# Transformer block: differential attention, gated convolution, gated feed-forward

A Trainium2 kernel in Tile, and a series of changes to it. Each change is traced through the code, then its result is given.

The kernel runs one list of weight units: each is loaded by DMA, split into a rounded high part and a remainder, and multiplied on TensorE in three float32r products, with ScalarE, VectorE and, in some units, an accumulating DMA doing the splitting. The input and output projections use plain accumulation in PSUM, while the feed-forward blocks after the first and the down passes form seven products from sums of operand blocks and gather them in eight banks, four in `acc` and four in `aux`. Epilogues are generators that `resume` steps in the order in which `start` appended them, so their instructions fall between those of the units. Rotating tags hold the weights (`raw`, `wb`), the split activations (`lhi`, `llo`) and the sums (`sum0` to `sum3`). The framework derives the semaphores from the order of accesses in the code, and a tile takes a slot at its first write.

## The inputs

The reference program's inputs, by name, type and shape:

~~~text
x: float32 [1, 256, 2048]
norm1_g: float32 [1, 2048]
w_in: float32 [1, 2048, 5120]
q_norm_g: float32 [1, 128]
k_norm_g: float32 [1, 128]
lambda_q1: float32 [1, 128]
lambda_k1: float32 [1, 128]
lambda_q2: float32 [1, 128]
lambda_k2: float32 [1, 128]
subln_g: float32 [1, 256]
conv_w: float32 [1, 31, 1, 1024]
conv_b: float32 [1, 1024]
conv_ln_g: float32 [1, 1024]
conv_ln_b: float32 [1, 1024]
w_out: float32 [1, 2048, 2048]
norm2_g: float32 [1, 2048]
w_gate: float32 [1, 2048, 5632]
w_up: float32 [1, 2048, 5632]
w_down: float32 [1, 5632, 2048]
~~~

## The kernel

This version passes the check below. Parts that the changes do not touch are left out, as marked.

~~~python
import math
from collections import deque
from contextlib import ExitStack
import numpy as np
import concourse.bass as bass
import concourse.tile as tile
from concourse import mybir
from concourse.masks import make_identity
from concourse._compat import with_exitstack
F32 = mybir.dt.float32
F32R = mybir.dt.float32r
AF = mybir.ActivationFunctionType
ALU = mybir.AluOpType
AX = mybir.AxisListType
P = 128
D = 2048
S = 256
NM = S // P
CHUNK = 64
H = 4
DH = 128
E = 2 * DH
CC = 1024
NCT = CC // P
W = 31
FF = 5632
KD = D // P
N = 512
LINE = 128
EPS = 1e-6
LN_EPS = 1e-5
LAMBDA_INIT = 0.8 - 0.6 * math.exp(0.0)
THETA = 10000.0
MASKED = -3.0e38
ROWS = (("norm1_g", "g1", KD), ("norm2_g", "g2", KD), ("subln_g", "sg", 2),
        ("conv_b", "cb", NCT), ("conv_ln_g", "lg", NCT), ("conv_ln_b", "lb", NCT))
VECS = ("q_norm_g", "k_norm_g", "lambda_q1", "lambda_k1", "lambda_q2", "lambda_k2")
NR = sum(n for _, _, n in ROWS)
AT = {key: sum(n for _, _, n in ROWS[:i]) for i, (_, key, _) in enumerate(ROWS)}
NK = 2
WARM = 17
XLOADS = {0: range(0, 1), 1: range(1, 4), 3: range(4, 8), 5: range(8, 12), 7: range(12, 16)}
XSQUARES = 4
XWHOLE = 40
FIRST_CUTS = (1, 1)
OPENING = KD // NK + 1
CONV_TILES = 2
AHEAD = 2
RAW_BUFS = 5
AUX = 4
LAG = (3, 2, 6)
HL_BUFS = 3
KTILE_US = 1.30
TAP_US = 0.396
CHAIN_US = 0.127
LO_US = 0.568
FGROUPS = (4, 4, 3)
HK = KD // 2
NS = 4
REST = [k for k in range(KD) if k % HK >= NS]
TWOS = [tuple(REST[i : i + 2]) for i in range(0, len(REST), 2)]
BY_DMA = dict(g=TWOS[:2], u=TWOS[1::2])
ORDER = "sggsggsuusuu"
FIRST_ORDER = "gsggsgsuusuu"
HD = N // P
NDS = (4, 4, 2)
DORDERS = {4: (ORDER, ORDER), 3: ("gguusggsuu", "gggsgsuuuu")}
DOWN_BY_DMA = {4: (dict(g=(1,), u=(1, 3)), dict(g=(0, 1), u=(1, 3))), 3: (dict(g=(), u=()),) * 2}
Q1, Q6, Q7, Q5, Q2, Q4, Q3, QX = range(8)
PRODUCTS = ((Q6, 5, 1), (Q7, 6, 2), (Q5, 4, 3), (Q4, 3, 0), (Q1, 0, 5), (Q2, 1, 6), (Q3, 2, 4))
SUMMED = 4
HI_AHEAD, LO_AHEAD = 3, 2
PAIR_AHEAD = 6
FIRSTS = [sum(FGROUPS[: g + 1]) for g in range(len(FGROUPS))]
def rope_constants():
    inv = np.float32(THETA) ** (-np.arange(0, DH, 2, dtype=np.float32) / np.float32(DH))
    ang = np.arange(S, dtype=np.float32)[:, None] * inv[None, :].astype(np.float32)
    c, s = np.cos(ang), np.sin(ang)
    return np.ascontiguousarray(
        np.stack([np.concatenate([c, c], -1), np.concatenate([-s, s], -1)], 1).astype(np.float32)
    )
def w_in_columns():
    q, k, v, a, g = (np.arange(1024) + 1024 * i for i in range(5))
    c = CONV_TILES * P
    conv = [part[i : i + c] for i in range(0, CC, c) for part in (g, a)]
    return np.concatenate([*conv, k[:N], q[:N], k[N:], q[N:], v])
@with_exitstack
def tile_block(
# ... lines 89 to 91 left out
):
    nc = tc.nc
    PSUM = bass.MemoryType.PSUM
    act, dve, pool, pe, sp = nc.scalar, nc.vector, nc.gpsimd, nc.tensor, nc.sync
    const = ctx.enter_context(tc.tile_pool(name="const", bufs=1))
    lhs = ctx.enter_context(tc.tile_pool(name="lhs", bufs=KD // 2))
    wp = ctx.enter_context(tc.tile_pool(name="wp", bufs=4))
    early = ctx.enter_context(tc.tile_pool(name="early", bufs=2))
    prestack = ExitStack()
    pre = prestack.enter_context(tc.tile_pool(name="pre", bufs=2))
    small = prestack.enter_context(tc.tile_pool(name="small", bufs=4))
    acc_ps = ctx.enter_context(tc.tile_pool(name="acc", bufs=4, space=PSUM))
    aux_ps = ctx.enter_context(tc.tile_pool(name="aux", bufs=AUX, space=PSUM))
    h = [pre.tile([P, D], F32, tag=f"h{m}", name=f"h{m}", bufs=1) for m in range(NM)]
    away = ctx.enter_context(tc.tile_pool(name="away", bufs=1, space=bass.MemoryType.DRAM))
    hd = [away.tile([P, D], F32, tag=f"hd{m}", name=f"hd{m}") for m in range(NM)]
    ident = const.tile([P, P], F32, tag="ident", name="ident")
    make_identity(nc, ident)
    neghalf = const.tile([P, 8], F32, tag="neghalf", name="neghalf")
    pool.memset(neghalf, -0.5)
    def warm_up(n):
        warm = aux_ps.tile([P, N], F32, tag="aux", name="ps_warm")
        for _ in range(n):
            pe.transpose(warm[:, :P], ident, ident)
    warm_up(WARM)
    cols = const.tile([P, NR], F32, tag="cols", name="cols")
    act.dma_start(out=cols, in_=gains)
    act.copy(small.tile([P, 8], F32, tag="rsq", name="first"), neghalf)
    def col(key, k):
        return cols[:, AT[key] + k : AT[key] + k + 1]
    cw = pre.tile([P, LINE * 2], F32, tag="cw", name="cw", bufs=1)[:, : NCT * W].rearrange("p (c w) -> p c w", c=NCT)
    gcs = {}
    neg_lam = const.tile([P, 1], F32, tag="neg_lam", name="neg_lam")
    rt = pre.tile([P, NM, 2, DH], F32, tag="vb", name="rt")
    gb = pre.tile([P, 2, DH], F32, tag="att", name="gb", bufs=4)
    lamv = pre.tile([P, 4, DH], F32, tag="vc", name="lamv")
    def late_loads():
        sp.dma_start(out=cw.rearrange("p c w -> p (c w)"), in_=conv_w)
        for t, v in ((gb, vecs[:2]), (lamv, vecs[2:])):
            sp.dma_start(out=t, in_=v.rearrange("(o v) d -> o v d", o=1).to_broadcast(list(t.shape)))
        sp.dma_start(out=rt, in_=rope.rearrange("(m p) c d -> p m c d", p=P))
    def late_constants():
# ... lines 134 to 140 left out
        for i, key in enumerate("qk"):
            for m in range(NM):
                t = pre.tile([P, 2, DH], F32, tag=f"gcs{key}{m}", name=f"gcs{key}{m}", bufs=1)
# ... lines 144 to 147 left out
        lp = pre.tile([P, 2, DH], F32, tag="att", name="lp", bufs=4)
# ... lines 149 to 152 left out
    ls = const.tile([P, 2], F32, tag="ls", name="ls")
    def negative_lambda():
        le = const.tile([P, 2], F32, tag="le", name="le")
        act.activation(le, ls, AF.Exp)
        pool.tensor_tensor(neg_lam, le[:, 1:2], le[:, 0:1], ALU.subtract)
        pool.tensor_scalar(neg_lam, neg_lam, 1.0, -LAMBDA_INIT, ALU.mult, ALU.add)
    def rsqrt_mean(dst, ss, n, eps):
        k = dst.shape[-1]
        t = small.tile([P, 8], F32, tag="rsq", name="rsq")
        pool.tensor_scalar(t[:, :k], ss, 1.0 / n, eps, ALU.mult, ALU.add)
        pool.tensor_tensor(dst, t[:, :k], neghalf[:, :k], ALU.pow)
    halves = {}
    def lhs_pair(pfx, k):
        if k % 2 == 0:
            halves[pfx] = lhs_two(pfx, k)
        return tuple(t[:, k % 2, :] for t in halves[pfx])
    def lhs_two(pfx, k):
        return tuple(lhs.tile([P, 2, S], F32R, tag=f"l{x}", name=f"{pfx}{x}{k}") for x in ("hi", "lo"))
    def split_scaled(pair, src, scale):
        hi, lo = pair
        act.activation(hi, src, AF.Copy, scale=scale)
        dve.scalar_tensor_tensor(lo, src, scale, hi.bitcast(F32), ALU.mult, ALU.subtract)
    running = []
    def start(gen):
        running.append(gen)
    def resume():
        chunks_done[0] += 1
        for g in list(running):
            if next(g, StopIteration) is StopIteration:
                running.remove(g)
    def lag(n):
        for _ in range(n):
            yield
    held = [0]
    def room(n, hold=0):
        while held[0] + n > AUX:
            yield
        held[0] += hold
    side = []
    credit = [0.0]
    turn = [0]
    def spend(us):
        credit[0] -= us
    def run_side():
        credit[0] = min(credit[0] + KTILE_US, KTILE_US)
        while side and credit[0] > 0:
            side_step()
    def side_step():
        two = side[:2]
        turn[0] += 1
        q = two[turn[0] % len(two)]
        spend(TAP_US if len(two) > 1 else TAP_US + CHAIN_US)
        q.popleft()()
        if not q:
            side.remove(q)
    chunks = []
    before = {}
    def block(w, cols, ks, xs, done=None, bkey=None, first=True, last=True, spare=False, cuts=()):
        ks = list(ks)
        cols = [(cols, N)] if isinstance(cols, int) else cols
# ... lines 213 to 224 left out
    def load_chunk(c):
        view = lambda t: t.rearrange("p (k n) -> p k n", n=c["width"])[:, : c["nk"]]
        c["view"] = view
        if c.get("spare_raw"):
            c["raw"] = view(early.tile([P, 4 * N], F32, tag="wb", name="raw")[:, : NK * N])
        else:
            c["raw"] = view(wp.tile([P, NK * N], F32, tag="raw", name="raw", bufs=RAW_BUFS))
        o = 0
        rows = c["w"].rearrange("(k p) n -> p k n", p=P)
        for col, n in c["cols"]:
            sp.dma_start(out=c["raw"][:, :, o : o + n], in_=rows[:, c["rows"], col : col + n])
            o += n
    def round_chunk(c):
        c["hi"] = c["view"](wp.tile([P, NK * N], F32R, tag="whi", name="whi", bufs=HL_BUFS))
        act.copy(c["hi"], c["raw"])
        if c["by_dma"]:
            c["lo"] = c["view"](wp.tile([P, NK * N], F32R, tag="wlo", name="wlo", bufs=HL_BUFS))
            act.activation(c["lo"], c["raw"], AF.Copy, scale=-1.0)
            pool.dma_start(out=c["lo"], in_=c["raw"].bitcast(F32R), accum_op=ALU.add)
    def split_chunk(c):
        if not c["by_dma"]:
            c["lo"] = c["view"](wp.tile([P, NK * N], F32R, tag="wlo", name="wlo", bufs=HL_BUFS))
            dve.tensor_tensor(c["lo"], c["raw"], c["hi"].bitcast(F32), ALU.subtract)
            spend(LO_US * c["nk"] * c["width"] / N)
    def operand(xs, k):
        while (pair := xs(k)) is None:
            while side:
                side_step()
            resume()
        return pair
    accs = {}
    def multiply(c):
        hi, lo = c["hi"], c["lo"]
        key = c["bkey"]
        if c["first"]:
            if c["spare"]:
# ... lines 261 to 263 left out
                accs[key] = [aux_ps.tile([P, N], F32, tag="aux", name="acc") for _ in range(NM)]
            else:
                accs[key] = [acc_ps.tile([P, N], F32, tag="acc", name="acc") for _ in range(NM)]
# ... lines 267 to 269 left out
        def first_half(m, j):
            ms = slice(m * P, (m + 1) * P)
            xhi, xlo = operand(c["xs"], c["k0"] + j)
            pe.matmul(ps[m], xhi[:, ms], hi[:, j, :], start=c["first"] and j == 0, stop=False)
            pe.matmul(ps[m], xlo[:, ms], hi[:, j, :], start=False, stop=False)
        def second_half(m, j):
            ms = slice(m * P, (m + 1) * P)
            xhi, _ = operand(c["xs"], c["k0"] + j)
            pe.matmul(ps[m], xhi[:, ms], lo[:, j, :], start=False, stop=c["last"] and j == nk - 1)
        if c is chunks[-1]:
            for m in range(NM):
                for half in (first_half, second_half):
                    for j in range(nk):
                        half(m, j)
        else:
            for j in range(nk):
                for m in range(NM):
# ... lines 287 to 295 left out
            start(c["done"](ps))
    def run_chunks():
        n = len(chunks)
        i = j = p = 0
        behind = [k for k in range(n) if chunks[k].get("kind") == "s"][NS]
        for t in range(n):
            hi_lead, lo_lead = lead(t)
            while j < min(i, t + 1 + lo_lead):
                chunks[j]["split"](chunks[j])
                j += 1
            while p < min(n, t + 1 + PAIR_AHEAD):
                if chunks[p].get("kind") == "s":
                    if p < behind and p > t + hi_lead:
                        break
                    load_pair(chunks[p])
                p += 1
            while i < min(n, t + 1 + hi_lead):
                if i in before:
                    before[i]()
                chunks[i]["load"](chunks[i])
                chunks[i]["round"](chunks[i])
                i += 1
                if hi_lead == lo_lead:
                    chunks[j]["split"](chunks[j])
                    j += 1
            while j < min(n, t + 1 + lo_lead):
                chunks[j]["split"](chunks[j])
                j += 1
            chunks[t]["multiply"](chunks[t])
            if chunks[t].get("prompt") and chunks[t]["done"]:
                resume()
        while running:
            resume()
    xT = {}
    rstd1 = [const.tile([P, 1], F32, tag=f"rstd1_{m}", name=f"rstd1_{m}") for m in range(NM)]
    def square_sum(src, accum, **kw):
        junk = pre.tile([P, N], F32, tag="junk", name="junk", bufs=1)
        act.activation(junk[:, : src.shape[-1]], src, AF.Square, accum_out=accum, **kw)
    qkT = {key: pre.tile([P, 2 * H, S], F32, tag=f"{key}T", name=f"{key}T", bufs=1) for key in "qk"}
    def x_load(ks):
        half = qkT["qk"[ks[0] // 8]]
        sp.dma_start(out=half[:, ks[0] % 8 : ks[-1] % 8 + 1, :], in_=xt[:, ks[0] : ks[-1] + 1, :])
    def x_split(ks):
        for k in ks:
            xT[k] = lhs_pair("x", k)
            split_scaled(xT[k], qkT["qk"[k // 8]][:, k % 8, :], col("g1", k))
    def x_square(n):
        part = lambda i: qkT["qk"[i // 2]][:, i % 2 * XSQUARES : (i % 2 + 1) * XSQUARES, :]
        act.activation(part(n), part(n), AF.Square)
        if n:
            dve.tensor_tensor(part(0), part(0), part(n), ALU.add)
    def x_norm():
        for n in range(KD // XSQUARES):
# ... lines 349 to 357 left out
        ps = aux_ps.tile([P, N], F32, tag="aux", name="ps_n")
# ... lines 359 to 361 left out
        ss = small.tile([P, NM], F32, tag="ss1", name="ss1")
# ... lines 363 to 369 left out
    NB = N // P
    HN = N // 2
    UP = NB * (S + W - 1)
    upad = [pre.tile([P, -(-UP // LINE) * LINE], F32, tag=f"upad{b}", name=f"upad{b}", bufs=1)[:, :UP].rearrange(
# ... lines 374 to 376 left out
    y = pre.tile([P, NCT, S], F32, tag="y", name="y", bufs=1)
    def glu_done(c0, nct, ps):
# ... lines 379 to 383 left out
        for m in range(NM):
            sig.append(pre.tile([P, HN], F32, tag="p1", name="sig"))
# ... lines 386 to 388 left out
        for m in range(NM):
            u = pre.tile([P, HN], F32, tag="wt", name="u", bufs=4)
# ... lines 391 to 395 left out
        pt = aux_ps.tile([P, 2, S], F32, tag="aux", name="ps_u")
# ... lines 397 to 406 left out
    def tap(k, ct):
        src = upad[ct // NB][:, ct % NB, k : k + S]
        wk = cw[:, ct, k : k + 1]
        dve.scalar_tensor_tensor(y[:, ct, :], src, wk, y[:, ct, :], ALU.mult, ALU.add)
        if k == W - 1:
            tapped[ct // NB] += 1
            if tapped[ct // NB] == NB:
                start(conv_back(ct // NB))
    tapped = [0, 0]
    ytok = {}
    stats = [small.tile([P, 2, dve.BN_STATS_DIM], F32, tag=f"stats{m}", name=f"stats{m}", bufs=1) for m in range(NM)]
    mixc = {}
    mixa = {}
    def conv_back(b):
# ... lines 421 to 423 left out
        for m in range(NM):
            pt = aux_ps.tile([P, N], F32, tag="aux", name="ps_y")
# ... lines 426 to 441 left out
        act.activation(small.tile([P, 8], F32, tag="rsq", name="first"), neghalf, AF.Silu)
        mv = small.tile([P, NM, 2], F32, tag="mv", name="mv")
        for m in range(NM):
            dve.bn_aggr(mv[:, m, :], stats[m].rearrange("p a b -> p (a b)"))
        lnr = small.tile([P, NM], F32, tag="lnr", name="lnr")
        rsqrt_mean(lnr, mv[:, :, 1], 1.0, LN_EPS)
        lnb = small.tile([P, NM], F32, tag="lnb", name="lnb")
# ... lines 449 to 455 left out
        for b in range(2):
            for t in range(NB // 2):
                yield from room(1)
                pt = aux_ps.tile([P, 2, S], F32, tag="aux", name="ps_ln")
# ... lines 460 to 463 left out
                for j in range(2):
                    ct = b * NB + 2 * t + j
                    z = pre.tile([P, S], F32, tag="p1", name="z")
                    act.activation(z, pt[:, j, :], AF.Silu, bias=col("lb", ct), scale=col("lg", ct))
                    hi = pre.tile([P, S], F32R, tag="mchi", name=f"mchi{ct}", bufs=NCT)
                    lo = pre.tile([P, S], F32R, tag="mclo", name=f"mclo{ct}", bufs=NCT)
# ... lines 470 to 474 left out
    v_sb = [pre.tile([P, H * E], F32, tag=f"v{m}", name=f"v{m}", bufs=1) for m in range(NM)]
# ... lines 476 to 489 left out
    def qk_rows(key, b, m, ps):
        G = N // DH
        spend(1.65)
        ss = small.tile([P, G], F32, tag="ssq", name="ssq")
        for j in range(G):
            square_sum(ps[:, j * DH : (j + 1) * DH], ss[:, j : j + 1], scale=rstd1[m])
        f = small.tile([P, G], F32, tag="fq", name="fq")
        rsqrt_mean(f, ss, DH, EPS)
        pool.tensor_scalar(f, f, rstd1[m], 0.0, ALU.mult, ALU.add)
        yield from lag(LAG[0])
        qn = pre.tile([P, G, DH], F32, tag="va", name="qn")
        for j in range(G):
            act.activation(qn[:, j, :], ps[:, j * DH : (j + 1) * DH], AF.Copy, scale=f[:, j : j + 1])
        yield from lag(LAG[1])
        t1 = pre.tile([P, G, DH], F32, tag="vb", name="t1")
        t2 = pre.tile([P, G, DH], F32, tag="vc", name="t2")
        tab = gcs[key, m]
        hd = DH // 2
        bc = lambda ap, n: ap.unsqueeze(1).to_broadcast([P, G, n])
        dve.tensor_tensor(t1, qn, bc(tab[:, 0, :], DH), ALU.mult)
        dve.tensor_tensor(t2[:, :, :hd], qn[:, :, hd:], bc(tab[:, 1, :hd], hd), ALU.mult)
        dve.tensor_tensor(t2[:, :, hd:], qn[:, :, :hd], bc(tab[:, 1, hd:], hd), ALU.mult)
        dve.tensor_tensor(t1, t1, t2, ALU.add)
        yield from lag(LAG[2])
        yield from room(1)
        pt = aux_ps.tile([P, G, P], F32, tag="aux", name="ps_qk")
        for j in range(G):
            pe.transpose(pt[:, j, :], t1[:, j, :], ident)
        act.copy(qkT[key][:, b * G : (b + 1) * G, m * P : (m + 1) * P], pt)
        placed.add((key, b, m))
    wTs = {}
    def attend_scores(hd):
        scs = []
        yield
        yield from room(2, 2)
        for m in range(NM):
            L = (m + 1) * P
            sc = aux_ps.tile([P, 2, S], F32, tag="aux", name="ps_s")
            for c in range(2):
                g = 2 * hd + c
                pe.matmul(sc[:, c, :L], qkT["q"][:, g, m * P : (m + 1) * P], qkT["k"][:, g, :L],
                          start=True, stop=True)
            scs.append(sc)
        yield from lag(2)
        nmxs, prs, sms = [], [], []
        for m in range(NM):
            L = (m + 1) * P
            sc = scs[m]
            dve.memset(sc[:CHUNK, :, L - CHUNK : L], MASKED)
            nmx = small.tile([P, 2], F32, tag="nmx", name="nmx")
            dve.tensor_reduce(nmx, sc[:, :, :L], AX.X, ALU.max, negate=True)
            nmxs.append(nmx)
        spend(0.1)
        yield from lag(3)
        for m in range(NM):
            L = (m + 1) * P
            pr = pre.tile([P, 2, S], F32, tag="pr", name="pr", bufs=4)
            sm = small.tile([P, 2], F32, tag="sm", name="sm")
# ... lines 548 to 555 left out
        for m in range(NM):
            r = small.tile([P, 2], F32, tag="r", name="r")
            dve.reciprocal(r, sms[m])
            a1 = small.tile([P, 1], F32, tag="a1", name="a1")
# ... lines 560 to 565 left out
        for m in range(NM):
            L = (m + 1) * P
            p1 = pre.tile([P, S], F32, tag="p1", name="p1")
# ... lines 569 to 572 left out
        for m in range(NM):
            L = (m + 1) * P
            wt = pre.tile([P, S], F32, tag="wt", name="wt", bufs=4)
# ... lines 576 to 580 left out
        pt = aux_ps.tile([P, 3, P], F32, tag="aux", name="ps_wt")
# ... lines 582 to 587 left out
    def v_done(b, ps):
        yield
        for m in range(NM):
            act.activation(v_sb[m][:, b * N : (b + 1) * N], ps[m], AF.Copy, scale=rstd1[m])
        yield
        for hd in (2 * b, 2 * b + 1):
            start(attend_values(hd))
            yield
    def attend_values(hd):
# ... lines 597 to 601 left out
        o = aux_ps.tile([P, NM, E], F32, tag="aux", name="ps_o")
# ... lines 603 to 607 left out
        ss = small.tile([P, NM], F32, tag="sso", name="sso")
        for m in range(NM):
            square_sum(o[:, m, :], ss[:, m : m + 1])
        r = small.tile([P, NM], F32, tag="ro", name="ro")
        rsqrt_mean(r, ss, E, EPS)
        yield from lag(2)
        for m in range(NM):
            at_ = pre.tile([P, E], F32, tag="att", name="att", bufs=4)
# ... lines 616 to 620 left out
        pt = aux_ps.tile([P, 2, S], F32, tag="aux", name="ps_at")
# ... lines 622 to 624 left out
        for e in range(2):
            mixa[2 * hd + e] = lhs_pair("a", 2 * hd + e) if hd >= 2 else tuple(
                pre.tile([P, S], F32R, tag=t, name=t, bufs=4) for t in ("mahi", "malo"))
# ... lines 628 to 631 left out
    ss2 = [const.tile([P, 4], F32, tag=f"ss2_{m}", name=f"ss2_{m}") for m in range(NM)]
    rstd2 = [const.tile([P, 1], F32, tag=f"rstd2_{m}", name=f"rstd2_{m}") for m in range(NM)]
    def out_done(n, ps):
# ... lines 635 to 640 left out
        for t in range(0, N // P, 2):
            k = n * (N // P) + t
            yield from room(1)
            pt = aux_ps.tile([P, 2, S], F32, tag="aux", name="ps_h")
# ... lines 645 to 647 left out
            if k % HK == 0:
                hn.append(early.tile([P, HK, S], F32, tag="wb", name="hn"))
# ... lines 650 to 661 left out
        if n == D // N - 1:
            yield
            for m in range(NM):
                ss = small.tile([P, 1], F32, tag="ssh", name="ssh")
# ... lines 666 to 670 left out
            ffn["pool"] = ctx.enter_context(tc.tile_pool(name="ffn", bufs=1))
            start(make_forms())
    ffn = {}
    actT = {}
    sil = {}
    def silu_done(ps):
        yield
        for m in range(NM):
            sil[m] = ffn["pool"].tile([P, N], F32, tag=f"sum{m}", name="sil")
            act.activation(sil[m], ps[m], AF.Silu, scale=rstd2[m])
    def up_done(j, ps):
        fp = ffn["pool"]
        aa = []
        for m in range(NM):
            a = fp.tile([P, N], F32, tag=f"sum{2 + m}", name="a")
            dve.scalar_tensor_tensor(a, ps[m], rstd2[m], sil[m], ALU.mult, ALU.mult)
            aa.append(a)
        yield from lag(4)
        yield from transposed(j, aa)
    def transposed(j, aa):
        last = j + 1 in FIRSTS and NDS[group_of(j)[0]] < HD
        b = j - group_of(j)[1]
        for t in range(N // P // 2):
            pool_, tag = (acc_ps, "acc") if last else (aux_ps, "aux")
            pt = pool_.tile([P, 2, S], F32, tag=tag, name="ps_a")
            for i in range(2):
                for m in range(NM):
                    c = (2 * t + i) * P
                    pe.transpose(pt[:, i, m * P : (m + 1) * P], aa[m][:, c : c + P], ident)
            g = group_of(j)[0]
            nd = NDS[g]
            if b < 2 and 2 * t < nd:
                if not b and not t:
                    raw_act[g] = ffn["pool"].tile([P, 2, nd, S], F32, tag="draw", name="raw_act")
                act.copy(raw_act[g][:, b, 2 * t : 2 * t + 2, :], pt)
                yield from lag(3 if last else 6)
                if b and 2 * t + 2 == nd:
                    start(make_down_forms(g))
                continue
            hi, lo = lhs_two("a", j * (N // P) + 2 * t)
            act.copy(hi, pt)
            yield from lag(1 if last else 2)
            dve.tensor_tensor(lo, pt, hi.bitcast(F32), ALU.subtract)
            for i in range(2):
                actT[j * (N // P) + 2 * t + i] = (hi[:, i, :], lo[:, i, :])
            yield from lag(1 if last else 4)
    def group_of(j):
        j0 = 0
        for g, nb in enumerate(FGROUPS):
            if j < j0 + nb:
                return g, j0
            j0 += nb
    raw_act = {}
    down_forms = {}
    def make_down_forms(g):
        nd = NDS[g]
        gap = lambda: lag(5 if FGROUPS[g] == 4 else 2)
        raw = raw_act.pop(g)
        a11, a21 = (raw[:, 0, :, m * P : (m + 1) * P] for m in range(NM))
        a12, a22 = (raw[:, 1, :, m * P : (m + 1) * P] for m in range(NM))
        one = lambda tag, dt, name: lhs.tile([P, 4, P], dt, tag=tag, name=name)[:, :nd]
        hi = [one("lhi", F32R, "dhi") for _ in range(4)]
        lo = [one("llo", F32R, "dlo") for _ in range(4)]
        f4, f5, f6, f2 = (one(t, F32, "dsums") for t in ("lhi", "lhi", "llo", "llo"))
        act.copy(hi[0], a11)
        dve.scalar_tensor_tensor(f4, a21, -1.0, a22, ALU.mult, ALU.subtract)
        yield from gap()
        act.copy(hi[1], a12)
        dve.scalar_tensor_tensor(f5, f4, -1.0, a11, ALU.mult, ALU.subtract)
        yield from gap()
        act.activation(hi[2], a22, AF.Copy, scale=-1.0)
        dve.tensor_tensor(f6, a11, a21, ALU.subtract)
        yield from gap()
        hs = ffn["pool"].tile([P, 2, nd, P], F32R, tag="dhs", name="dhs")
        for i, f in ((0, f4), (1, f5)):
            act.copy(hs[:, i], f)
        dve.tensor_tensor(f2, a12, f5, ALU.subtract)
        yield from gap()
        act.copy(hi[3], f2)
        for i, a in ((0, a11), (1, a12)):
            dve.tensor_tensor(lo[i], a, hi[i].bitcast(F32), ALU.subtract)
            yield from gap()
        dve.scalar_tensor_tensor(lo[2], a22, -1.0, hi[2].bitcast(F32), ALU.mult, ALU.subtract)
        yield from gap()
        dve.tensor_tensor(lo[3], f2, hi[3].bitcast(F32), ALU.subtract)
        yield from gap()
        ls = ffn["pool"].tile([P, 4, nd, P], F32R, tag="draw", name="dls")
        act.copy(ls[:, 3], f6)
        for i, (f, h) in enumerate(((f4, hs[:, 0]), (f5, hs[:, 1]), (f6, ls[:, 3]))):
            dve.tensor_tensor(ls[:, i], f, h.bitcast(F32), ALU.subtract)
            if i:
                yield from gap()
        down_forms[g] = {f: (hi[i], lo[i]) for i, f in enumerate((0, 1, 3, 2))}
        down_forms[g].update({4: (hs[:, 0], ls[:, 0]), 5: (hs[:, 1], ls[:, 1]), 6: (ls[:, 3], ls[:, 2])})
    forms = {}
    def make_forms():
        fp = ffn["pool"]
        rep = fp.tile([P, S], F32, tag="sum1", name="rep")
# ... lines 769 to 771 left out
        ps = aux_ps.tile([P, N], F32, tag="aux", name="ps_r")
# ... lines 773 to 775 left out
        rb = fp.tile([P, S], F32, tag="sum2", name="rb")
# ... lines 777 to 784 left out
        chi = fp.tile([P, 2 * nr, S], F32R, tag="chi", name="chi")
        clo = fp.tile([P, 2 * nr, S], F32R, tag="clo", name="clo")
# ... lines 787 to 796 left out
        fhi = fp.tile([P, 7, NS, P], F32R, tag="fhi", name="fhi")
        flo = fp.tile([P, 7, NS, P], F32R, tag="flo", name="flo")
        f = fp.tile([P, 7, NS, P], F32, tag="wh", name="sums", bufs=2)
# ... lines 800 to 818 left out
    def load_pair(c):
        c["b"] = early.tile([P, 4, N], F32, tag="wb", name="wb")
        for i, kind in enumerate("ug"):
            w, col = c["from"][kind]
            sp.dma_start(out=c["b"][:, 2 * i : 2 * i + 2, :],
                         in_=w.rearrange("(k p) n -> p k n", p=P)[:, c["rows"], col : col + N])
    def round_pair(c):
        fp = ffn["pool"]
        assert "pair" in forms
        b = c["b"]
        c["t"] = t = fp.tile([P, 4, N], F32, tag="wt", name="wt")
        c["hi"] = fp.tile([P, 7, N], F32R, tag="wh", name="wh", bufs=2)
        dve.tensor_tensor(t[:, 2:4], b[:, 1:3], b[:, 0:1].to_broadcast([P, 2, N]), ALU.subtract)
        dve.tensor_tensor(t[:, 1], b[:, 1], t[:, 3], ALU.add)
        dve.tensor_tensor(t[:, 0], t[:, 1], b[:, 3], ALU.subtract)
        act.copy(c["hi"][:, SUMMED:], b[:, 1:])
    def split_pair(c):
        act.copy(c["hi"][:, :SUMMED], c["t"])
        lob = ffn["pool"].tile([P, 7 - SUMMED, N], F32R, tag="wlb", name="wlb", bufs=2)
        lot = ffn["pool"].tile([P, SUMMED, N], F32R, tag="wlt", name="wlt", bufs=2)
        dve.tensor_tensor(lob, c["b"][:, 1:], c["hi"][:, SUMMED:].bitcast(F32), ALU.subtract)
        dve.tensor_tensor(lot, c["t"], c["hi"][:, :SUMMED].bitcast(F32), ALU.subtract)
        c["lo"] = [lot[:, i] for i in range(SUMMED)] + [lob[:, i] for i in range(7 - SUMMED)]
    def sum_bank(c, i):
        sums = c["sums"]
        if i not in sums:
            tag, pool_ = ("acc", acc_ps) if i < 4 else ("aux", aux_ps)
            sums[i] = pool_.tile([P, N], F32, tag=tag, name=f"q{i}")
        return sums[i]
    def multiply_pair(c):
        while (fs := c["pairs"]()) is None:
            resume()
# ... lines 851 to 862 left out
    def multiply_two(c):
# ... lines 864 to 870 left out
        def first_half(m):
            ms = slice(m * P, (m + 1) * P)
            ps = sum_bank(c, qs[m])
            pe.matmul(ps, xs[i][0][:, ms], hi[:, i, :], start=i == 0 and bool(c["first"].get(qs[m])), stop=False)
            pe.matmul(ps, xs[i][1][:, ms], hi[:, i, :], start=False, stop=False)
        def second_half(m):
            ms = slice(m * P, (m + 1) * P)
            for i in range(2):
                pe.matmul(sum_bank(c, qs[m]), xs[i][0][:, ms], lo[:, i, :], start=False,
                          stop=i == 1 and bool(c["last"].get(qs[m])))
        if c is chunks[-1]:
            for m in range(NM):
                for i in range(2):
                    first_half(m)
                second_half(m)
        else:
            for i in range(2):
                for m in range(NM):
# ... lines 889 to 895 left out
    def fast_block(order, pairs, twos, sources, operands, half, whole, by_dma=dict(g=(), u=())):
        units, sums = [], {}
        left = dict(s=list(pairs), g=list(twos), u=list(twos))
        for kind in order:
            what = left[kind].pop(0)
            c = dict(kind=kind, sums=sums, done=None, first={}, last={}, rows=what["rows"], **operands)
            if kind == "s":
                c.update(p=what["p"], load=lambda c: None, round=round_pair, split=split_pair, multiply=multiply_pair,
                         uses=[q for q, _, _ in PRODUCTS])
                c["from"] = sources
            else:
                w, col = sources[kind]
                c.update(ks=what["ks"], w=w, nk=2, width=N, cols=[(col, N)], by_dma=what["k"] in by_dma[kind],
                         load=load_chunk, round=round_chunk, split=split_chunk, multiply=multiply_two,
                         uses=(Q3, QX) if kind == "u" else (Q2, Q4))
            units.append(c)
        assert not any(left.values())
        for q in range(8):
            users = [c for c in units if q in c["uses"]]
            users[0]["first"][q] = users[-1]["last"][q] = True
        [c for c in units if c["kind"] != "u"][-1]["done"] = half
        units[-1].update(done=whole, prompt=True)
        chunks.extend(units)
    def gate_up_block(j):
        fast_block(ORDER if j > 1 else FIRST_ORDER, [dict(p=p, rows=slice(p, p + HK + 1, HK)) for p in range(NS)],
                   [dict(ks=ks, rows=slice(ks[0], ks[1] + 1, ks[1] - ks[0]), k=ks) for ks in TWOS],
                   dict(g=(w_gate, j * N), u=(w_up, j * N)),
                   dict(pairs=lambda: forms.get("pair"), plain=lambda k: forms["plain"][k]),
                   products_done, lambda sums: block_done(j, sums),
                   BY_DMA if j > 1 and j not in FIRSTS else dict(g=(), u=BY_DMA["u"]))
    def down_pass(g, j0, nb):
        k0 = j0 * HD
        nd = NDS[g]
        ks = [k for k in range(nb * HD) if k >= 2 * HD or k % HD >= nd]
        twos = [dict(ks=(k0 + a, k0 + b), rows=slice(k0 + a, k0 + b + 1, b - a), k=i)
                for i, (a, b) in enumerate(zip(ks[::2], ks[1::2]))]
        for i, order in enumerate(DORDERS[nb]):
            n = 2 * i
            end = {}
            fast_block(order, [dict(p=p, rows=slice(k0 + p, k0 + p + HD + 1, HD)) for p in range(nd)], twos,
                       dict(g=(w_down, n * N), u=(w_down, (n + 1) * N)),
                       dict(pairs=lambda: down_forms.get(g), plain=actT.get),
                       lambda sums, n=n, end=end: down_half(g, n, sums, end),
                       lambda sums, n=n, end=end: down_whole(g, n, sums, end), DOWN_BY_DMA[nb][i])
    halfway = {}
    def bank_sums(q):
        w1, u2, u3, w4 = (ffn["pool"].tile([P, N], F32, tag=f"sum{i}", name=f"sum{i}") for i in range(4))
        act.copy(w1, q[Q1])
        yield
        dve.tensor_tensor(u2, q[Q6], w1, ALU.add)
        dve.tensor_tensor(u3, q[Q7], u2, ALU.add)
        dve.tensor_tensor(w4, q[Q5], u3, ALU.add)
        dve.tensor_tensor(u2, q[Q5], u2, ALU.add)
        dve.tensor_tensor(w1, q[Q2], w1, ALU.add)
        dve.tensor_tensor(u3, q[Q4], u3, ALU.add)
        return (w1, u3), (u2, w4)
    def products_done(q):
        g, u = yield from bank_sums(q)
        for t in g:
            act.activation(t, t, AF.Silu)
        halfway.update(g=g, u=u)
    def block_done(j, q):
        while "g" not in halfway:
            yield
        g, u = halfway.pop("g"), halfway.pop("u")
        for m, i in enumerate((Q3, QX)):
            dve.tensor_tensor(u[m], q[i], u[m], ALU.add)
        for m in range(NM):
            dve.tensor_tensor(u[m], u[m], g[m], ALU.mult)
        yield from lag(4)
        yield from transposed(j, u)
    hend = []
    def at_end(g, n):
        return g == len(FGROUPS) - 1 and n + 2 == D // N
    def fetch_end():
        t = ffn["pool"].tile([P, 7, NS, P], F32, tag="fhi", name="hend")
        t = t.rearrange("p a b c -> p (a b c)")
        for m in range(NM):
            hend.append(t[:, m * 2 * N : (m + 1) * 2 * N])
            sp.dma_start(out=hend[m], in_=hd[m][:, D - 2 * N :])
    def down_half(g, n, q, end):
        gs, us = yield from bank_sums(q)
        for m in range(NM):
            cs = slice(n * N, (n + 1) * N)
            if not at_end(g, n):
                pool.dma_start(out=hd[m][:, cs], in_=gs[m], accum_op=ALU.add)
            else:
                dve.tensor_tensor(hend[m][:, :N], hend[m][:, :N], gs[m], ALU.add)
                pool.dma_start(out=out[m * P : (m + 1) * P, cs], in_=hend[m][:, :N])
        yield
        if at_end(g, n):
            for m in range(NM):
                dve.tensor_tensor(hend[m][:, N:], hend[m][:, N:], us[m], ALU.add)
        end.update(us=us)
    def down_whole(g, n, q, end):
        while "us" not in end:
            yield
        us = end["us"]
        for m, i in enumerate((Q3, QX)):
            if not at_end(g, n):
                dve.tensor_tensor(us[m], q[i], us[m], ALU.add)
                pool.dma_start(out=hd[m][:, (n + 1) * N : (n + 2) * N], in_=us[m], accum_op=ALU.add)
                continue
            w = N // 2
            for a in range(0, N, w):
                hs = hend[m][:, N + a : N + a + w]
                dve.tensor_tensor(hs, hs, q[i][:, a : a + w], ALU.add)
                sp.dma_start(out=out[m * P : (m + 1) * P, (n + 1) * N + a : (n + 1) * N + a + w], in_=hs)
        if g == len(FGROUPS) - 1 and not at_end(g, n):
            fetch_end()
            yield from lag(6)
            for m in range(NM):
                cs = slice(n * N, (n + 2) * N)
                pool.dma_start(out=out[m * P : (m + 1) * P, cs], in_=hd[m][:, cs])
    fx, fh = xT.get, hT.get
    fm = lambda k: mixa.get(k) if k < 8 else mixc.get(k - 8)
    done = [lambda ps, c0=c0: glu_done(c0, CONV_TILES, ps) for c0 in range(0, NCT, CONV_TILES)]
    for b in range(2):
        done += [lambda ps, key=key, b=b: qk_done(key, b, ps) for key in "kq"]
    done += [lambda ps, b=b: v_done(b, ps) for b in range(2)]
    for i, d in enumerate(done):
        block(w_in, i * N, range(KD), fx, d, cuts=() if i else FIRST_CUTS)
    for ks, first, last in ((range(0, 4), True, False), (range(4, 8), False, False), (range(8, 16), False, True)):
        for n in range(3):
            block(w_out, n * N, ks, fm, (lambda ps, n=n: out_done(n, ps)) if last else None,
                  bkey=("o", n), first=first, last=last, spare=n == 2)
    block(w_out, 3 * N, range(16), fm, lambda ps: out_done(3, ps))
    for i, c in enumerate(chunks[OPENING:-12]):
        c["spare_raw"] = i % 3 == 2
    j0 = 0
    for g, nb in enumerate(FGROUPS):
# ... lines 1027 to 1037 left out
    def opening(i):
        def begin():
            if i in XLOADS:
                x_load(XLOADS[i])
            x_split(chunks[i]["ks"])
            if not i:
                start(x_norm())
        return begin
    def x_whole():
        for m in range(NM):
            sp.dma_start(out=h[m], in_=x[m * P : (m + 1) * P, :])
# ... lines 1049 to 1053 left out
_FLAT = {"x": (S, D), "xt": None, "w_in": (D, 5120), "conv_w": (W, CC), "w_out": (D, D), "w_gate": (D, FF),
         "w_up": (D, FF), "w_down": (FF, D)}
def kernel(**inputs):
# ... lines 1057 to 1067 left out
    for name, a in given.items():
        a = np.ascontiguousarray(a)
        arrays[f"in_{name}_dram"] = a
        args.append(nc.dram_tensor(f"in_{name}_dram", a.shape, mybir.dt.from_np(a.dtype), kind="ExternalInput").ap())
    args.append(nc.dram_tensor("out_0_dram", (S, D), F32, kind="ExternalOutput").ap())
# ... lines 1073 to 1077 left out
~~~

## The check

Each version is built for the chip and then run in the instruction-level simulator with its race detector on. The run must end, and the outputs must be finite and agree with the reference within bounds. A version can fail by a data race (a PSUM bank conflict among them), a semaphore race, a deadlock, NaN or inf, wrong values, a read of memory that it has not written, or a refusal by the build. The simulator fills memory that was never written with NaN and refuses most reads of bytes that still belong to an earlier tile. Tile gives a tile its slot at its first write; tiles of one tag take their slots in the order in which the code first writes them, while other ready work may be reordered; a deadlock over slots is found when the kernel is built.

## Change 1, to the kernel above

This one passes the check and is taken as given; some later changes start from it.

~~~diff
--- before.py
+++ after.py
@@ -63,9 +63,10 @@
 ORDER = "sggsggsuusuu"
 FIRST_ORDER = "gsggsgsuusuu"
 HD = N // P
-NDS = (4, 4, 2)
-DORDERS = {4: (ORDER, ORDER), 3: ("gguusggsuu", "gggsgsuuuu")}
-DOWN_BY_DMA = {4: (dict(g=(1,), u=(1, 3)), dict(g=(0, 1), u=(1, 3))), 3: (dict(g=(), u=()),) * 2}
+NDS = (3, 3, 2)
+DORDERS = {4: ("gguusggsugsuu", "sggsuggsguuuu"), 3: ("gguusggsuu", "gggsgsuuuu")}
+DOWN_BY_DMA = {4: (dict(g=(), u=(2, 4)), dict(g=(2,), u=(2,))), 3: (dict(g=(), u=()),) * 2}
+HD_LAG = 3
 Q1, Q6, Q7, Q5, Q2, Q4, Q3, QX = range(8)
 PRODUCTS = ((Q6, 5, 1), (Q7, 6, 2), (Q5, 4, 3), (Q4, 3, 0), (Q1, 0, 5), (Q2, 1, 6), (Q3, 2, 4))
 SUMMED = 4
@@ -688,7 +689,7 @@
         yield from lag(4)
         yield from transposed(j, aa)
     def transposed(j, aa):
-        last = j + 1 in FIRSTS and NDS[group_of(j)[0]] < HD
+        last = j + 1 in FIRSTS
         b = j - group_of(j)[1]
         for t in range(N // P // 2):
             pool_, tag = (acc_ps, "acc") if last else (aux_ps, "aux")
@@ -702,9 +703,19 @@
             if b < 2 and 2 * t < nd:
                 if not b and not t:
                     raw_act[g] = ffn["pool"].tile([P, 2, nd, S], F32, tag="draw", name="raw_act")
-                act.copy(raw_act[g][:, b, 2 * t : 2 * t + 2, :], pt)
+                n = min(2, nd - 2 * t)
+                act.copy(raw_act[g][:, b, 2 * t : 2 * t + n, :], pt[:, :n])
+                if n == 1:
+                    k = j * (N // P) + 2 * t + 1
+                    if not b:
+                        odd[g] = lhs_two("a", k)
+                    hi, lo = (x[:, b, :] for x in odd[g])
+                    act.copy(hi, pt[:, 1])
+                    yield from lag(2)
+                    dve.tensor_tensor(lo, pt[:, 1], hi.bitcast(F32), ALU.subtract)
+                    actT[k] = hi, lo
                 yield from lag(3 if last else 6)
-                if b and 2 * t + 2 == nd:
+                if b and 2 * t + n == nd:
                     start(make_down_forms(g))
                 continue
             hi, lo = lhs_two("a", j * (N // P) + 2 * t)
@@ -720,7 +731,7 @@
             if j < j0 + nb:
                 return g, j0
             j0 += nb
-    raw_act = {}
+    raw_act, odd = {}, {}
     down_forms = {}
     def make_down_forms(g):
         nd = NDS[g]
@@ -729,8 +740,8 @@
         a11, a21 = (raw[:, 0, :, m * P : (m + 1) * P] for m in range(NM))
         a12, a22 = (raw[:, 1, :, m * P : (m + 1) * P] for m in range(NM))
         one = lambda tag, dt, name: lhs.tile([P, 4, P], dt, tag=tag, name=name)[:, :nd]
-        hi = [one("lhi", F32R, "dhi") for _ in range(4)]
-        lo = [one("llo", F32R, "dlo") for _ in range(4)]
+        hi = [one("lhi", F32R, "dhi") for _ in range(3)]
+        lo = [one("llo", F32R, "dlo") for _ in range(3)]
         f4, f5, f6, f2 = (one(t, F32, "dsums") for t in ("lhi", "lhi", "llo", "llo"))
         act.copy(hi[0], a11)
         dve.scalar_tensor_tensor(f4, a21, -1.0, a22, ALU.mult, ALU.subtract)
@@ -741,7 +752,9 @@
         act.activation(hi[2], a22, AF.Copy, scale=-1.0)
         dve.tensor_tensor(f6, a11, a21, ALU.subtract)
         yield from gap()
-        hs = ffn["pool"].tile([P, 2, nd, P], F32R, tag="dhs", name="dhs")
+        hs = ffn["pool"].tile([P, 4, nd, P], F32R, tag="dhs", name="dhs")
+        hi.append(hs[:, 2])
+        lo.append(hs[:, 3])
         for i, f in ((0, f4), (1, f5)):
             act.copy(hs[:, i], f)
         dve.tensor_tensor(f2, a12, f5, ALU.subtract)
@@ -975,6 +988,9 @@
             sp.dma_start(out=hend[m], in_=hd[m][:, D - 2 * N :])
     def down_half(g, n, q, end):
         gs, us = yield from bank_sums(q)
+        if not at_end(g, n):
+            end.update(us=us)
+            yield from lag(HD_LAG)
         for m in range(NM):
             cs = slice(n * N, (n + 1) * N)
             if not at_end(g, n):
@@ -994,13 +1010,17 @@
         for m, i in enumerate((Q3, QX)):
             if not at_end(g, n):
                 dve.tensor_tensor(us[m], q[i], us[m], ALU.add)
-                pool.dma_start(out=hd[m][:, (n + 1) * N : (n + 2) * N], in_=us[m], accum_op=ALU.add)
                 continue
             w = N // 2
             for a in range(0, N, w):
                 hs = hend[m][:, N + a : N + a + w]
                 dve.tensor_tensor(hs, hs, q[i][:, a : a + w], ALU.add)
                 sp.dma_start(out=out[m * P : (m + 1) * P, (n + 1) * N + a : (n + 1) * N + a + w], in_=hs)
+        if not at_end(g, n):
+            if FGROUPS[g] > 3:
+                yield from lag(HD_LAG)
+            for m in range(NM):
+                pool.dma_start(out=hd[m][:, (n + 1) * N : (n + 2) * N], in_=us[m], accum_op=ALU.add)
         if g == len(FGROUPS) - 1 and not at_end(g, n):
             fetch_end()
             yield from lag(6)
~~~

## Change 2, on top of change 1

~~~diff
--- before.py
+++ after.py
@@ -988,9 +988,6 @@
             sp.dma_start(out=hend[m], in_=hd[m][:, D - 2 * N :])
     def down_half(g, n, q, end):
         gs, us = yield from bank_sums(q)
-        if not at_end(g, n):
-            end.update(us=us)
-            yield from lag(HD_LAG)
         for m in range(NM):
             cs = slice(n * N, (n + 1) * N)
             if not at_end(g, n):
~~~

The change removes from `down_half` the early `end.update(us=us)` and the `HD_LAG` wait, so the `gs` accumulates follow `bank_sums` directly and `us` is published after the later `yield`. Two things are to be checked: whether `down_whole` still reads banks `Q3` and `QX` before later code needs their slots, and whether its accumulates from `us` precede the next first writes of those `sum` tags.

`down_half` is started after the last unit that is not `u`, and `down_whole` after the final unit, whose `prompt` flag calls `resume()` at once. `start` appends, so `down_half` steps first in every turn. It needs three turns: the copy of `q[Q1]`, then the sums and the `gs` accumulates, then `end.update(us=us)`. Two units follow index 10 in the first four-block order and four follow index 8 in the second. So `us` is published when `down_whole` takes its first step, and `while "us" not in end:` covers any shortfall. The adds that read `q[Q3]` and `q[QX]` need only finished banks and `us`, so a later unit that wants an `aux` slot can wait for them without a circle.

After the adds, in a four-block group, `down_whole` waits three turns and then accumulates from `us`. The next `bank_sums` follows index 8 of the second order, nine units later, or index 9 of `ORDER`, ten units later. Each unit calls `resume` at least twice, so these reads of `sum1` and `sum3` come first. The `gs` reads stand directly after the sums.

Verdict: it passes the check.

Result: the version passed the check.

## Change 3, on top of change 1

~~~diff
--- before.py
+++ after.py
@@ -740,8 +740,8 @@
         a11, a21 = (raw[:, 0, :, m * P : (m + 1) * P] for m in range(NM))
         a12, a22 = (raw[:, 1, :, m * P : (m + 1) * P] for m in range(NM))
         one = lambda tag, dt, name: lhs.tile([P, 4, P], dt, tag=tag, name=name)[:, :nd]
-        hi = [one("lhi", F32R, "dhi") for _ in range(3)]
-        lo = [one("llo", F32R, "dlo") for _ in range(3)]
+        hi = [one("lhi", F32R, "dhi") for _ in range(4)]
+        lo = [one("llo", F32R, "dlo") for _ in range(4)]
         f4, f5, f6, f2 = (one(t, F32, "dsums") for t in ("lhi", "lhi", "llo", "llo"))
         act.copy(hi[0], a11)
         dve.scalar_tensor_tensor(f4, a21, -1.0, a22, ALU.mult, ALU.subtract)
@@ -752,9 +752,7 @@
         act.activation(hi[2], a22, AF.Copy, scale=-1.0)
         dve.tensor_tensor(f6, a11, a21, ALU.subtract)
         yield from gap()
-        hs = ffn["pool"].tile([P, 4, nd, P], F32R, tag="dhs", name="dhs")
-        hi.append(hs[:, 2])
-        lo.append(hs[:, 3])
+        hs = ffn["pool"].tile([P, 2, nd, P], F32R, tag="dhs", name="dhs")
         for i, f in ((0, f4), (1, f5)):
             act.copy(hs[:, i], f)
         dve.tensor_tensor(f2, a12, f5, ALU.subtract)
~~~

The change takes four `dhi` and four `dlo` tiles from `lhs` instead of three, and narrows `dhs` to two entries, so the fourth form no longer lives there. Two things are to be checked: whether the `lhi` and `llo` tiles held until a group's down pass, the `odd` pair included, fit the `KD // 2` slots, and whether `hi[3]` and `lo[3]` are written before `down_forms` hands them out.

In a four-block group `lhi` holds one `odd` tile, now four `dhi`, the sums `f4` and `f5`, and two tiles per plain block. `make_down_forms` writes `hi[3]` after four gaps of five turns and reaches `ls` only after eight. Block 2's transposes come before `ls`: these 1 + 4 + 2 = 7 tiles and its first `hi` make eight, and `KD // 2` is eight.

Its second `act.copy(hi, pt)` needs a ninth. The `odd` tile, the forms and block 2's first tile wait for the down pass. `f4` and `f5` wait for the `ls` subtractions, which follow `act.copy(ls[:, 3], f6)` in the generator. That copy stands behind the blocked one on ScalarE, whose instructions `tc.manual_schedule()` keeps in the order written. So neither sum is released. Even without them, 1 + 4 + 4 = 9 tiles would have to live until the down pass.

The second place holds in the code: `act.copy(hi[3], f2)` and the subtract into `lo[3]` stand before `down_forms[g]` is assigned. The build still finds no free `lhi` slot.

Verdict: it deadlocks.

Result: the version deadlocked.

~~~text
DeadlockException: Deadlock detected!
Tile ahi10_4537 (needed by I-4539, InstTensorCopy from kernel.py::722) is waiting for a slot of tag 'lhi' of pool 'lhs' (bufs=8); all of that tag's slots are held by ahi3_3852, ahi8_4464, dhi_4264, dhi_4265, dhi_4266, dhi_4267, dsums_4272, dsums_4273.
Tile wb_4696 (needed by I-4697, InstDMACopy from kernel.py::834) is waiting for a slot of tag 'wb' (without tag= or offset=, a tile's tag is its name) of pool 'early' (bufs=2); all of that tag's slots are held by wb_4418, wb_4511.
If the tiles on a line above must be live at the same time, raise bufs= for their tag or give some of them another tag.
  line 1091, in kernel: with tile.TileContext(nc) as tc, tc.manual_schedule():
~~~

## Change 4, to the kernel above

~~~diff
--- before.py
+++ after.py
@@ -65,12 +65,14 @@
 HD = N // P
 NDS = (4, 4, 2)
 DORDERS = {4: (ORDER, ORDER), 3: ("gguusggsuu", "gggsgsuuuu")}
-DOWN_BY_DMA = {4: (dict(g=(1,), u=(1, 3)), dict(g=(0, 1), u=(1, 3))), 3: (dict(g=(), u=()),) * 2}
+HD_LAG = 3
+DOWN_BY_DMA = {4: (dict(g=(0, 1), u=(1,)),) * 2, 3: (dict(g=(), u=()),) * 2}
 Q1, Q6, Q7, Q5, Q2, Q4, Q3, QX = range(8)
 PRODUCTS = ((Q6, 5, 1), (Q7, 6, 2), (Q5, 4, 3), (Q4, 3, 0), (Q1, 0, 5), (Q2, 1, 6), (Q3, 2, 4))
 SUMMED = 4
 HI_AHEAD, LO_AHEAD = 3, 2
-PAIR_AHEAD = 6
+PAIR_BUFS = 2
+SILU_LAG = 1
 FIRSTS = [sum(FGROUPS[: g + 1]) for g in range(len(FGROUPS))]
 def rope_constants():
     inv = np.float32(THETA) ** (-np.arange(0, DH, 2, dtype=np.float32) / np.float32(DH))
@@ -296,31 +298,53 @@
             start(c["done"](ps))
     def run_chunks():
         n = len(chunks)
-        i = j = p = 0
-        behind = [k for k in range(n) if chunks[k].get("kind") == "s"][NS]
+        i = j = 0
+        pairs = [k for k in range(n) if chunks[k].get("kind") == "s"]
+        raws = [k for k in range(n) if chunks[k].get("kind") != "s" and not chunks[k].get("spare_raw")]
+        loaded, split = set(), set()
+        def load(k):
+            if k not in loaded:
+                loaded.add(k)
+                if k in before:
+                    before[k]()
+                chunks[k]["load" if chunks[k].get("kind") != "s" else "fetch"](chunks[k])
+        def split_next():
+            chunks[j]["split"](chunks[j])
+            split.add(j)
+        ahead = [[k for k in which if k >= pairs[2]] for which in (raws, pairs)]
+        place = [{k: a for a, k in enumerate(which)} for which in (raws, pairs)]
+        def freed(side, t):
+            which, bufs = ((raws, RAW_BUFS), (pairs, PAIR_BUFS))[side]
+            if not ahead[side] or pairs[2] - 1 not in loaded:
+                return None
+            k = which[place[side][ahead[side][0]] - bufs]
+            return k if k in split and (t >= k or not chunks[k]["by_dma"]) else None
+        def load_freed(t):
+            while True:
+                ready = [(k, side) for side in range(2) if (k := freed(side, t)) is not None]
+                if not ready:
+                    return
+                load(ahead[min(ready)[1]].pop(0))
         for t in range(n):
             hi_lead, lo_lead = lead(t)
             while j < min(i, t + 1 + lo_lead):
-                chunks[j]["split"](chunks[j])
+                split_next()
                 j += 1
-            while p < min(n, t + 1 + PAIR_AHEAD):
-                if chunks[p].get("kind") == "s":
-                    if p < behind and p > t + hi_lead:
-                        break
-                    load_pair(chunks[p])
-                p += 1
+            load_freed(t)
             while i < min(n, t + 1 + hi_lead):
-                if i in before:
-                    before[i]()
-                chunks[i]["load"](chunks[i])
+                load(i)
+                for which in ahead:
+                    if i in which:
+                        which.remove(i)
                 chunks[i]["round"](chunks[i])
                 i += 1
                 if hi_lead == lo_lead:
-                    chunks[j]["split"](chunks[j])
+                    split_next()
                     j += 1
             while j < min(n, t + 1 + lo_lead):
-                chunks[j]["split"](chunks[j])
+                split_next()
                 j += 1
+            load_freed(t)
             chunks[t]["multiply"](chunks[t])
             if chunks[t].get("prompt") and chunks[t]["done"]:
                 resume()
@@ -713,7 +737,9 @@
             dve.tensor_tensor(lo, pt, hi.bitcast(F32), ALU.subtract)
             for i in range(2):
                 actT[j * (N // P) + 2 * t + i] = (hi[:, i, :], lo[:, i, :])
-            yield from lag(1 if last else 4)
+            yield from lag(1 if last else 3 if closing(j) else 4)
+    def closing(j):
+        return j + 1 in FIRSTS and NDS[group_of(j)[0]] == HD
     def group_of(j):
         j0 = 0
         for g, nb in enumerate(FGROUPS):
@@ -900,7 +926,7 @@
             what = left[kind].pop(0)
             c = dict(kind=kind, sums=sums, done=None, first={}, last={}, rows=what["rows"], **operands)
             if kind == "s":
-                c.update(p=what["p"], load=lambda c: None, round=round_pair, split=split_pair, multiply=multiply_pair,
+                c.update(p=what["p"], fetch=load_pair, by_dma=False, round=round_pair, split=split_pair, multiply=multiply_pair,
                          uses=[q for q, _, _ in PRODUCTS])
                 c["from"] = sources
             else:
@@ -951,18 +977,23 @@
         return (w1, u3), (u2, w4)
     def products_done(q):
         g, u = yield from bank_sums(q)
+        halfway.update(u=u)
+        yield from lag(SILU_LAG)
         for t in g:
             act.activation(t, t, AF.Silu)
-        halfway.update(g=g, u=u)
+        halfway.update(g=g)
     def block_done(j, q):
-        while "g" not in halfway:
-            yield
-        g, u = halfway.pop("g"), halfway.pop("u")
+        while "u" not in halfway:
+            yield
+        u = halfway.pop("u")
         for m, i in enumerate((Q3, QX)):
             dve.tensor_tensor(u[m], q[i], u[m], ALU.add)
+        while "g" not in halfway:
+            yield
+        g = halfway.pop("g")
         for m in range(NM):
             dve.tensor_tensor(u[m], u[m], g[m], ALU.mult)
-        yield from lag(4)
+        yield from lag(6 if closing(j) else 4)
         yield from transposed(j, u)
     hend = []
     def at_end(g, n):
@@ -975,6 +1006,9 @@
             sp.dma_start(out=hend[m], in_=hd[m][:, D - 2 * N :])
     def down_half(g, n, q, end):
         gs, us = yield from bank_sums(q)
+        if not at_end(g, n):
+            end.update(us=us)
+            yield from lag(HD_LAG)
         for m in range(NM):
             cs = slice(n * N, (n + 1) * N)
             if not at_end(g, n):
@@ -994,13 +1028,17 @@
         for m, i in enumerate((Q3, QX)):
             if not at_end(g, n):
                 dve.tensor_tensor(us[m], q[i], us[m], ALU.add)
-                pool.dma_start(out=hd[m][:, (n + 1) * N : (n + 2) * N], in_=us[m], accum_op=ALU.add)
                 continue
             w = N // 2
             for a in range(0, N, w):
                 hs = hend[m][:, N + a : N + a + w]
                 dve.tensor_tensor(hs, hs, q[i][:, a : a + w], ALU.add)
                 sp.dma_start(out=out[m * P : (m + 1) * P, (n + 1) * N + a : (n + 1) * N + a + w], in_=hs)
+        if not at_end(g, n):
+            if FGROUPS[g] > 3:
+                yield from lag(HD_LAG)
+            for m in range(NM):
+                pool.dma_start(out=hd[m][:, (n + 1) * N : (n + 2) * N], in_=us[m], accum_op=ALU.add)
         if g == len(FGROUPS) - 1 and not at_end(g, n):
             fetch_end()
             yield from lag(6)
~~~

The change makes `run_chunks` issue later weight loads as `raw` and `wb` slots come free, and adds `SILU_LAG`, `HD_LAG` and `closing` delays to the block and down-pass epilogues. Two things are to be checked: whether each load issued by `load_freed` follows the last readers of the tile whose slot it takes, and whether the delayed reads of `sum` tiles precede the next first writes of those tags.

For the next unit of a side, `freed` takes the unit `bufs` places back, five in `raws` and two in `pairs`, and returns it only if `k in split`. `j` advances in order, so `round` and `split` have been called for it and all earlier units. The last read of `c["b"]` is the `lob` subtract in `split_pair`; of `c["raw"]`, the subtract in `split_chunk` or the accumulate in `round_chunk`. In the latter case the load also waits for `t >= k`. Each load thus follows those reads in the code, and `loaded` prevents a second one.

In closing blocks 3 and 7 the transposes of `u` wait longer. But the down pass's `g` unit at index 5 takes columns 14 and 15, made from the last of them, and `bank_sums` follows index 9. In other blocks the second transposes come ten turns or fewer after the multiply, the next `bank_sums` follows ten units after it, and earlier generators step first; for block 10 it is six turns against eight units. In down passes of `ORDER`, accumulates lag three turns, while ten units separate `down_whole` from the next `bank_sums`. In the last group `down_whole` does not wait, and six units separate the two.

Verdict: it passes the check.

Result: the version passed the check.

## Change 5, on top of change 1

~~~diff
--- before.py
+++ after.py
@@ -740,8 +740,8 @@
         a11, a21 = (raw[:, 0, :, m * P : (m + 1) * P] for m in range(NM))
         a12, a22 = (raw[:, 1, :, m * P : (m + 1) * P] for m in range(NM))
         one = lambda tag, dt, name: lhs.tile([P, 4, P], dt, tag=tag, name=name)[:, :nd]
-        hi = [one("lhi", F32R, "dhi") for _ in range(3)]
-        lo = [one("llo", F32R, "dlo") for _ in range(3)]
+        hi = [one("lhi", F32R, "dhi") for _ in range(4)]
+        lo = [one("llo", F32R, "dlo") for _ in range(4)]
         f4, f5, f6, f2 = (one(t, F32, "dsums") for t in ("lhi", "lhi", "llo", "llo"))
         act.copy(hi[0], a11)
         dve.scalar_tensor_tensor(f4, a21, -1.0, a22, ALU.mult, ALU.subtract)
~~~

The change requests four `dhi` and four `dlo` tiles instead of three, while `hs[:, 2]` and `hs[:, 3]` are still appended, so `hi` and `lo` have five entries each. Two things are to be checked: whether the `lhi` and `llo` tiles held until a group's down pass fit the `KD // 2` slots, and whether every entry that `down_forms` selects from `hi` and `lo` has been written.

`hi` and `lo` start with four tiles from `lhs`, and `hs[:, 2]` and `hs[:, 3]` become their fifth entries. The fourth `dhi` is therefore `hi[3]`, written by `act.copy(hi[3], f2)`, and takes a slot. By block 2's second transposes, the `odd` tile, four `dhi`, and the sums `f4` and `f5` take seven slots of `lhi`. With block 2's first `hi` that is eight, and `KD // 2` is eight.

The second `act.copy(hi, pt)` of that block waits. The `odd` tile, the forms and the first plain tile are kept for the down pass. `f4` and `f5` are kept for the `ls` subtractions, whose tile is opened by `act.copy(ls[:, 3], f6)`. That copy comes later on ScalarE, whose instructions `tc.manual_schedule()` keeps in the order written, so it cannot pass the waiting one. The circle is closed; with both sums gone, 1 + 4 + 4 = 9 would still exceed eight.

`down_forms` selects indices 0 to 3 only, all written in the generator, and index 4 is never read. The second place holds, but the slots run out first.

Verdict: it deadlocks.

Result: the version deadlocked.

~~~text
DeadlockException: Deadlock detected!
Tile ahi10_4537 (needed by I-4539, InstTensorCopy from kernel.py::722) is waiting for a slot of tag 'lhi' of pool 'lhs' (bufs=8); all of that tag's slots are held by ahi3_3852, ahi8_4464, dhi_4264, dhi_4265, dhi_4266, dhi_4267, dsums_4272, dsums_4273.
Tile wb_4696 (needed by I-4697, InstDMACopy from kernel.py::836) is waiting for a slot of tag 'wb' (without tag= or offset=, a tile's tag is its name) of pool 'early' (bufs=2); all of that tag's slots are held by wb_4418, wb_4511.
If the tiles on a line above must be live at the same time, raise bufs= for their tag or give some of them another tag.
  line 1093, in kernel: with tile.TileContext(nc) as tc, tc.manual_schedule():
~~~
